# Decoder step with token mixing, retention, cross-attention and an MLP

A Trainium2 kernel in Tile, and a series of changes to it. Each change is traced through the code, then its result is given.

The kernel keeps 320 tokens feature-major in the SBUF tile `X` and streams weight blocks through `stage` slots by DMA in the order of `plan`. Each large product uses high and low `F32R` parts of both operands: `gemm2` and `gemm_tok` issue three matmuls for each 128-row chunk and output bank (two for the stacked bank of `gemm_tok`) into PSUM banks tagged `mm` and `at`, and an `evac` closure moves the sums out on `V` and `A`. Each weight block of such a product pops one list from `late` if there is one, and `hook` places other work, such as norms, retention and attention, at a chosen step inside a later block. Tile orders reads and writes across engines and gives each tagged tile a slot at its first write, once an earlier tile has been released.

## The inputs

The reference program's inputs, by name, type and shape:

~~~text
x_prompt: float32 [1, 256, 1024]
x_sample: float32 [8, 8, 1024]
state_ret: float32 [1, 8, 4, 128, 256]
cache_win_k: float32 [1, 8, 128, 4, 64]
cache_win_v: float32 [1, 8, 128, 4, 64]
cache_mem_k: float32 [2, 8, 256, 4, 256]
cache_mem_v: float32 [2, 8, 256, 4, 256]
mem_prompt: float32 [1, 256, 1024]
g_mix: float32 [2, 1024]
w_in_e: float32 [1, 1024, 5120]
sgu_ln_g: float32 [1, 1024]
sgu_ln_b: float32 [1, 1024]
w_spatial: float32 [1, 4, 128, 128]
b_spatial: float32 [1, 4, 128]
w_out_e: float32 [1, 2048, 1024]
w_qkv_o: float32 [1, 1024, 1536]
b_qkv_o: float32 [1, 1536]
sinks: float32 [1, 16]
w_out_o: float32 [1, 1024, 1024]
b_out_o: float32 [1, 1024]
g_cross: float32 [2, 1024]
g_mem: float32 [2, 1024]
w_mq: float32 [2, 1024, 1024]
w_mk: float32 [2, 1024, 1024]
w_mv: float32 [2, 1024, 1024]
w_mo: float32 [2, 1024, 1024]
g_ffn: float32 [2, 1024]
w_up: float32 [2, 1024, 4096]
w_down: float32 [2, 4096, 1024]
g_final: float32 [1024]
~~~

## The kernel

This version passes the check below. Parts that the changes do not touch are left out, as marked.

~~~python
from contextlib import ExitStack
import numpy as np
import concourse.bass as bass
import concourse.tile as tile
from concourse import mybir
from concourse._compat import with_exitstack
F32 = mybir.dt.float32
F32R = mybir.dt.float32r
I32 = mybir.dt.int32
AF = mybir.ActivationFunctionType
ALU = mybir.AluOpType
AXX = mybir.AxisListType.X
PSUM = bass.MemoryType.PSUM
P = 128
NT = 320
NPR = 256
KC = 8
EPS = 1e-6
NEG = -1.0e30
W2 = 5
JF, JS = 11, 5
CV = {}
# ... lines 23 to 28 left out
CVW = _o
CE = {}
# ... lines 31 to 35 left out
CEW = _o
CSW = max(CEW, 3072)
CO = {}
# ... lines 39 to 42 left out
COW = _o
class InOrder:
    on = False
    def __init__(self, tc, eng):
        self.tc, self.eng = tc, eng
# ... lines 48 to 58 left out
def decoder_step(ctx: ExitStack, tc: tile.TileContext, d, plan):
    nc = tc.nc
    V, A, G, T, S = nc.vector, nc.scalar, nc.gpsimd, nc.tensor, nc.sync
    V, A, G, T = [InOrder(tc, e) for e in (V, A, G, T)]
    pool = ctx.enter_context(tc.tile_pool(name="sb", bufs=1))
    pmm = ctx.enter_context(tc.tile_pool(name="pmm", bufs=1, space=PSUM))
    cnt = [0]
    def sb(shape, tag, bufs=1, dt=F32):
        cnt[0] += 1
        return pool.tile(list(shape), dt, tag=tag, bufs=bufs, name=f"{tag}_{cnt[0]}")
    def bank(kind="mm"):
        cnt[0] += 1
        return pmm.tile([P, 512], F32, tag=kind, bufs=4, name=f"{kind}_{cnt[0]}")
    X = sb([P, KC, NT], "X")
# ... lines 73 to 77 left out
    RBM = sb([P, NPR], "RBM")
    def cvc(name, i=0, n=1):
        o = CV[name][0] + i
        return cv[:, o:o + n]
    V.memset(ones, 1.0)
    A.dma_start(cv, d["cv"])
    WEIGHTS = ("w_in", "w_out_e", "w_qkv", "w_out_o", "w_mq", "w_mk", "w_mv", "w_mo", "w_up", "w_down")
    EXTRA = {("vc", 0, 0, 0): "HH", ("vc", 0, 0, 1): "HL", ("vc", 0, 1, 0): "HH", ("vc", 0, 1, 1): "HL",
             ("vc", 1, 0, 0): "HH", ("vc", 1, 0, 1): "HL", ("vc", 1, 0, 2): "HH", ("vc", 1, 0, 3): "HL", ("mem",): "k8a"}
    at = [0]
    staged, halves = {}, {}
    def stage(i):
        if i not in staged:
            ex = EXTRA.get(plan[i])
            if ex is None:
                staged[i] = sb([P, 2048], "stage", 3)
            elif ex == "k8a":
                staged[i] = sb([P, 2048], ex)
            else:
                staged[i] = sb([P, KC, NT], ex, 2).rearrange("p c t -> p (c t)")[:, :2048]
            if i > 1:
                S.dma_start(staged[i], d["ws"][i])
        return staged[i]
# ... lines 101 to 133 left out
    def ahead_of(*keys):
        for key in keys:
            i = plan.index(key)
            stage(i)
            split(i)
    late = []
    def hook(i, *fs, j=7):
        while len(late) <= i:
            late.append([])
        late[i].extend((j, f) for f in fs)
    def due(todo, j0, j1):
        for j, f in todo:
            if j0 <= j < j1:
                f()
    def gemm2(key, ah, al, n, evac, k0=0, nk=KC, serial=False):
        hl = weights(key)
        todo = late.pop(0) if late else []
        hold = (-1, None) in todo
        if hold:
            late[0].append((JS, lambda: evac(ps)))
        npair = KC // nk
        for pr in range(npair):
            ps = [bank(), bank()]
            for j in range(2 * nk):
                k, oc = (j % nk, j // nk) if serial else (j // 2, j % 2)
                o = k * 256 * npair + (2 * pr + oc) * P
                hi, lo = hl[o // 1024]
                o %= 1024
                T.matmul(ps[oc][:, :n], hi[:, o:o + P], ah[:, k0 + k, :n], start=(k == 0), stop=False)
                T.matmul(ps[oc][:, :n], hi[:, o:o + P], al[:, k0 + k, :n], start=False, stop=False)
                T.matmul(ps[oc][:, :n], lo[:, o:o + P], ah[:, k0 + k, :n], start=False, stop=(k == nk - 1))
                if serial and k == nk - 1:
                    evac(ps[oc:oc + 1], oc)
                due(todo, 2 * nk * pr + j, 2 * nk * pr + j + 1)
            if npair == 1:
                if not hold and not serial:
                    evac(ps)
            else:
                evac(ps, pr)
    def gemm_tok(keys, ah, al, stk, nw, evac):
        nt = 2 if stk is None else 3
        ps = [bank("at" if i == 2 else "mm") for i in range(nt)]
        kper = 2048 // nw
        k = 0
        for key in keys:
            hl = weights(key)
            todo = late.pop(0) if late else []
            for kk in range(kper):
                hi, lo = hl[kk * nw // 1024]
                o = (kk * nw) % 1024
                f, l = (k + kk == 0), (k + kk == KC - 1)
                for tb in range(2):
                    c = slice(tb * P, (tb + 1) * P)
                    T.matmul(ps[tb][:, :nw], ah[:, k + kk, c], hi[:, o:o + nw], start=f, stop=False)
                    T.matmul(ps[tb][:, :nw], ah[:, k + kk, c], lo[:, o:o + nw], start=False, stop=False)
                    T.matmul(ps[tb][:, :nw], al[:, k + kk, c], hi[:, o:o + nw], start=False, stop=l)
                due(todo, kk * 16 // kper, (kk + 1) * 16 // kper)
            if nt == 3:
                for kk in range(kper):
                    hi, lo = hl[kk * nw // 1024]
                    o = (kk * nw) % 1024
                    f, l = (k + kk == 0), (k + kk == KC - 1)
                    T.matmul(ps[2][:, :nw], stk[:, k + kk, :], hi[:, o:o + nw], start=f, stop=False)
                    T.matmul(ps[2][:, :nw], stk[:, k + kk, :], lo[:, o:o + nw], start=False, stop=l)
            k += kper
        evac(ps)
    def gemm_pair(keys, ah, al, n, evacs):
        hl = [weights(key) for key in keys]
        todo = [late.pop(0) if late else [] for _ in keys]
        ps = [bank("at"), bank("at"), bank(), bank()]
        for k in range(KC):
            for i in range(4):
                o = k * 256 + (i % 2) * P
                hi, lo = hl[i // 2][o // 1024]
                o %= 1024
                T.matmul(ps[i][:, :n], hi[:, o:o + P], ah[:, k, :n], start=(k == 0), stop=False)
                T.matmul(ps[i][:, :n], hi[:, o:o + P], al[:, k, :n], start=False, stop=False)
                T.matmul(ps[i][:, :n], lo[:, o:o + P], ah[:, k, :n], start=False, stop=(k == KC - 1))
            due(todo[k // 4], (k % 4) * 4, (k % 4) * 4 + 4)
        for i in range(2):
            evacs[i](ps[2 * i:2 * i + 2])
# ... lines 215 to 222 left out
    def rstd_tok(sq, nb, y, last=None):
# ... lines 224 to 230 left out
        rsqrt_into(y, t, [P, nb])
    def rstd_feat(nb, y, RB, ncol):
        dg = sb([P, 512], "w2", W2)
        pb = bank("at")
        for j in range(nb):
            w = min(P, ncol - j * P)
            V.tensor_scalar(dg[:, j * P:j * P + w], ident[:, P - w:], y[:, j:j + 1], None, op0=ALU.mult)
        T.matmul(pb[:, :ncol], ones, dg[:, :ncol], start=True, stop=True)
        A.activation(RB, pb[:, :ncol], AF.Copy)
    class Norm:
        def __init__(self, gname, tok=False):
            self.g, self.tok = gname, tok
        def square(self, c):
# ... lines 244 to 302 left out
    def fold_sample(ps, w, top):
        a, b = (slice(64, 128), slice(0, 64)) if top else (slice(0, 64), slice(64, 128))
        lo = sb([P, 512], "w2", W2)
        A.activation(lo[a, :w], ps[b, :w], AF.Copy)
        o = sb([P, 512], "w2", W2)
        V.tensor_tensor(o[a, :w], ps[a, :w], lo[a, :w], op=ALU.add)
        return o[a, :w]
    def out(name, i, src):
        G.dma_start(d[name][i], src)
    zt = [None]
    def new_z():
        zt[0] = sb([P, 2080], "Z")
        G.memset(zt[0], 0.0)
    def zdiag(blk, bg):
        o = blk * 256 + bg * 128
        return zt[0][:, o:o + 160].rearrange("p (b x) -> p b x", x=40)[:, :, 0:8]
    def zcols(blk, bg, b):
        o = blk * 256 + bg * 128 + b * 32
        return zt[0][:, o:o + 32]
    class Mem:
        def __init__(self, l):
            self.l = l
# ... lines 325 to 327 left out
        def load(self):
            self.mt = nxt(("mem",)).rearrange("p (c m) -> p c m", c=KC)
        def squares(self, c0):
            if c0 == 0:
# ... lines 332 to 339 left out
        def round(self, c0, n):
# ... lines 341 to 344 left out
            for c in range(c0, c0 + n):
                g = cvc(f"g_mem{self.l}", c)
                A.activation(self.mh[:, c, :NPR], mt[:, c], AF.Copy, scale=g)
                V.scalar_tensor_tensor(self.ml[:, c, :NPR], mt[:, c], g, self.mh[:, c, :NPR].bitcast(F32),
                                       op0=ALU.mult, op1=ALU.subtract)
        def mk(self, g):
            if g == 0:
                self.mkT = sb([P, 2048], "k8a").rearrange("p (c t) -> p c t", c=KC)
            def evac(ps):
                for i in range(2):
                    V.tensor_tensor(self.mkT[:, 2 * g + i], ps[i][:, :NPR], RBM, op=ALU.mult)
            gemm2(("w_mk", self.l, g), self.mh, self.ml, NPR, evac)
            if g == 3:
                out("mem_k", self.l, self.mkT.rearrange("p c m -> p (c m)"))
        def mv(self, b):
            if b == 0:
                self.MV = sb([P, 2048], "k8b").rearrange("p (c t) -> p c t", c=2)
            def evac(ps):
                for mc in range(2):
                    A.activation(self.MV[:, mc, b * 512:(b + 1) * 512], ps[mc], AF.Copy, scale=rsM[:, mc:mc + 1])
            gemm_tok([("w_mv", self.l, b, 0), ("w_mv", self.l, b, 1)], self.mh, self.ml, None, 512, evac)
            if b == 1:
                out("mem_v", self.l, self.MV.rearrange("p c m -> p (c m)"))
    class Cross:
        SC = 1.0 / 16.0
        def __init__(self, l, nm, mem, nxt_norm):
            self.l, self.nm, self.mem, self.nn = l, nm, mem, nxt_norm
            self.ss, self.pp, self.sm, self.rr = {}, {}, {}, {}
        def start(self):
            self.QP = sb([P, 3200], "k10")[:, :2048].rearrange("p (c t) -> p c t", c=KC)
            kk = sb([P, 1024], "k4")
            cc = sb([P, CSW], "cst")
            self.ps_s = kk[:, :512].rearrange("p (c t) -> p c t", c=2)
            self.ot = kk[:, 512:1024].rearrange("p (c t) -> p c t", c=2)
            self.PT = cc[:, :2048].rearrange("p (h c t) -> p h c t", h=4, c=2)
        def mq(self, g):
            def evac(ps):
                for i in range(2):
                    c = 2 * g + i
                    for bg in range(2):
                        o = NPR + bg * 32
                        V.tensor_tensor(zdiag(c, bg),
                                        ps[i][:, o:o + 32].rearrange("p (b t) -> p b t", b=4),
                                        self.nm.RB[:, o:o + 32].rearrange("p (b t) -> p b t", b=4), op=ALU.mult)
                    V.tensor_tensor(self.QP[:, c], ps[i][:, :NPR], self.nm.RB[:, :NPR], op=ALU.mult)
            gemm2(("w_mq", self.l, g), self.nm.h, self.nm.l, NT, evac)
        def kc(self, hp, b):
            if b == 0:
                self.ss[hp] = bank("at")
            kt = nxt(("kc", self.l, hp, b)).rearrange("p (h g c m) -> p h g c m", h=2, g=2, c=2)
            for dc in range(2):
                for h2 in range(2):
                    for bg in range(2):
                        r0 = h2 * 64 + bg * 32
                        T.matmul(self.ss[hp][r0:r0 + 32, :256],
                                 zcols(2 * (2 * hp + h2) + dc, bg, b), kt[:, h2, bg, dc],
                                 start=(b == 0 and dc == 0), stop=(b == 3 and dc == 1))
# ... lines 402 to 409 left out
        def sample_softmax(self, hp):
            self.rr[hp] = sb([P, 1], "c_rr", 2)
            self.softmax(self.ss[hp][:, :256].unsqueeze(1), self.ps_s[:, hp:hp + 1], self.rr[hp], 1)
        def sample_tr(self, hp):
            tp = bank("at")
            for mc in range(2):
                T.transpose(tp[:, mc * P:(mc + 1) * P], self.ps_s[:, hp, mc * P:(mc + 1) * P], ident)
            for mc in range(2):
                for h2 in range(2):
                    for bg in range(2):
                        o = mc * P + h2 * 64 + bg * 32
                        V.tensor_copy(zdiag((2 * hp + h2) * 2 + mc, bg),
                                      tp[:, o:o + 32].rearrange("p (b t) -> p b t", b=4))
        def s1(self, n, hp):
            sp = bank("at")
            for h2 in range(2):
                h = 2 * hp + h2
                for dc in range(2):
                    T.matmul(sp[:, h2 * 256:(h2 + 1) * 256], self.QP[:, 2 * h + dc, n * P:(n + 1) * P],
                             self.mem.mkT[:, 2 * h + dc], start=(dc == 0), stop=(dc == 1))
            pp = sb([P, 512], "w2", W2).rearrange("p (h t) -> p h t", h=2)
            sm = sb([P, 2], "c_sm", 4)
            self.softmax(sp.rearrange("p (h m) -> p h m", h=2), pp, sm, 2)
            for h in range(2):
                V.tensor_scalar(pp[:, h], pp[:, h], sm[:, h:h + 1], None, op0=ALU.mult)
            self.pp[n, hp] = pp
        def s2(self, n, hp):
            pp = self.pp.pop((n, hp))
            tp = bank("at")
            for h2 in range(2):
                for mc in range(2):
                    T.transpose(tp[:, (h2 * 2 + mc) * P:(h2 * 2 + mc + 1) * P], pp[:, h2, mc * P:(mc + 1) * P], ident)
            A.activation(self.PT[:, 2 * hp:2 * hp + 2, :, n * P:(n + 1) * P],
                         tp.rearrange("p (h c q) -> p h c q", h=2, c=2), AF.Copy)
        def vc(self, hp, b):
            if b == 0:
                self.ss[hp] = bank("at")
            vt = nxt(("vc", self.l, hp, b)).rearrange("p (h g c e) -> p h g c e", h=2, g=2, c=2)
            os_ = self.ss[hp]
            for mc in range(2):
                for h2 in range(2):
                    for bg in range(2):
                        r0 = h2 * 64 + bg * 32
                        T.matmul(os_[r0:r0 + 32, :256],
                                 zcols((2 * hp + h2) * 2 + mc, bg, b), vt[:, h2, bg, mc],
                                 start=(b == 0 and mc == 0), stop=(b == 3 and mc == 1))
            if b == 3:
                V.tensor_scalar(self.ot[:, hp], os_[:, :256], self.rr[hp], None, op0=ALU.mult)
        def pv(self, hp):
            if hp == 0:
                self.OH = sb([P, KC, NT], "HH", 2, F32R)
                self.OL = sb([P, KC, NT], "HL", 2, F32R)
            tp = bank("at")
            for dc in range(2):
                T.transpose(tp[:, dc * P:(dc + 1) * P], self.ot[:, hp, dc * P:(dc + 1) * P], ident)
            for h2 in range(2):
                h = 2 * hp + h2
                for dc in range(2):
                    c = 2 * h + dc
                    po = bank("at")
                    for mc in range(2):
                        T.matmul(po[:, :NPR], self.mem.MV[:, mc, c * P:(c + 1) * P], self.PT[:, h, mc],
                                 start=(mc == 0), stop=(mc == 1))
                    A.activation(self.OH[:, c, :NPR], po[:, :NPR], AF.Copy)
                    V.tensor_tensor(self.OL[:, c, :NPR], po[:, :NPR], self.OH[:, c, :NPR].bitcast(F32), op=ALU.subtract)
            c = slice(4 * hp, 4 * hp + 4)
            oh, ol = [t[:, c, NPR:NT].rearrange("p (h d) t -> p h d t", h=2) for t in (self.OH, self.OL)]
            tv = tp[:, :256].rearrange("p (d h t) -> p h d t", d=2, h=2)
            A.activation(oh, tv, AF.Copy)
            V.tensor_tensor(ol, tv, oh.bitcast(F32), op=ALU.subtract)
        def mo(self, kh, g):
            nn = self.nn if kh == 1 else None
            gemm2(("w_mo", self.l, kh, g), self.OH, self.OL, NT,
                  lambda ps, pr: resid(ps, 4 * g + 2 * pr, nn), k0=4 * kh, nk=4)
    def cross(l, nm, mem, nn, ahead):
        c = Cross(l, nm, mem, nn)
        c.start()
        if not ahead:
            hook(2, lambda: in_order(mem.prep, (1,)))
            hook(3, lambda: in_order(mem.prep, (2,)))
        hook(3, lambda: c.kc(0, 0), lambda: c.kc(0, 1))
        if ahead:
            hook(0, lambda: ahead_of(("vc", 1, 0, 2), ("vc", 1, 0, 3)))
        for g in range(4):
            c.mq(g)
        if ahead:
            c.kc(0, 2)
            c.kc(0, 3)
            c.s1(0, 0)
            c.s1(1, 0)
            c.sample_softmax(0)
            c.kc(1, 0)
            c.kc(1, 1)
            c.s2(0, 0)
            c.s1(0, 1)
            c.sample_tr(0)
            c.s2(1, 0)
            c.s1(1, 1)
            c.kc(1, 2)
            c.kc(1, 3)
            c.s2(0, 1)
            c.vc(0, 0)
            c.vc(0, 1)
            c.sample_softmax(1)
            c.s2(1, 1)
            c.vc(0, 2)
            c.vc(0, 3)
            c.sample_tr(1)
        else:
            hook(1, lambda: c.kc(0, 2), lambda: c.kc(0, 3))
            hook(2, lambda: c.sample_softmax(0))
            hook(3, lambda: c.sample_tr(0), lambda: c.kc(1, 0), lambda: c.kc(1, 1))
            for g in range(4):
                mem.mk(g)
            hook(0, lambda: c.s1(0, 0))
            hook(1, lambda: c.kc(1, 2), lambda: c.kc(1, 3), lambda: c.s1(1, 0))
            hook(2, lambda: c.s2(0, 0), lambda: c.sample_softmax(1), lambda: c.s1(0, 1))
            hook(3, lambda: c.vc(0, 0), lambda: c.vc(0, 1), lambda: c.s2(1, 0), lambda: c.s1(1, 1),
                 lambda: c.sample_tr(1))
            mem.mv(0)
            mem.mv(1)
            ahead_of(("vc", 0, 0, 2), ("vc", 0, 0, 3), ("vc", 0, 1, 0), ("vc", 0, 1, 1))
            c.vc(0, 2)
            c.vc(0, 3)
            c.s2(0, 1)
            c.s2(1, 1)
        ahead_of(("vc", l, 1, 0), ("vc", l, 1, 1), ("w_mo", l, 0, 0))
        c.vc(1, 0)
        c.vc(1, 1)
        c.pv(0)
        hook(1, lambda: c.vc(1, 2), lambda: c.vc(1, 3))
        c.mo(0, 0)
        c.mo(0, 1)
        c.pv(1)
# ... lines 544 to 546 left out
    def mlp(l, nm, nn, hook=None):
        HQ = {}
        def up(q):
# ... lines 550 to 552 left out
            for g in range(4):
                def evac(ps, i0=0, g=g):
                    for i in range(len(ps)):
                        c = 2 * g + i0 + i
                        t = sb([P, NT], "t0", 2)
                        V.scalar_tensor_tensor(t, ps[i][:, :NT], 0.0, nm.RB, op0=ALU.max, op1=ALU.mult)
                        s = sb([P, NT], "t1", 3)
                        A.activation(s, t, AF.Square)
                        A.activation(hh[:, c], s, AF.Copy)
                        V.tensor_tensor(hl[:, c], s, hh[:, c].bitcast(F32), op=ALU.subtract)
                gemm2(("w_up", l, q * 4 + g), nm.h, nm.l, NT, evac, serial=(g == 3))
        def down(q):
            hh, hl = HQ.pop(q)
            for g in range(4):
                gemm2(("w_down", l, q, g), hh, hl, NT,
                      lambda ps, i=0, g=g: resid(ps, 2 * g + i, nn if q == 3 else None),
                      serial=(q == 3 and g == 3))
# ... lines 570 to 582 left out
    nm = Norm("g_mix0", True)
    st0, st1 = stage(0), stage(1)
    split(0)
    split(1)
    def part(i, o, w):
        S.dma_start((st0, st1)[i][:, o:o + w], d["ws"][i][:, o:o + w])
    def rows(c, n):
        S.dma_start(X[:, c:c + n], d["x"][:, c * NT:(c + n) * NT])
# ... lines 591 to 596 left out
    for c in range(2, KC, 2):
        rows(c, 2)
        part(0, c * 256, 512)
        part(1, c * 256, 512)
    stage(2)
    S.dma_start(ident, d["ident"])
    ssd = sb([P, NT], "sqt", 2)[:, :P]
    def open_chunk(c):
        nm.chunk(c, sq=False)
        if c < 2 or c % 2 == 0:
            w = 256 if c < 2 else 512
# ... lines 608 to 619 left out
    hook(1, squares, j=15)
    ce = sb([P, CSW], "cst")[:, :CEW]
    def cec(name, i=0, n=None):
        o, w = CE[name]
        return ce[:, o + i:o + (w if n is None else i + n)]
    lnt = sb([P, KC, NT], "HH", 2).rearrange("p a c -> p (a c)")
    lngb = lnt[:, :2048]
    XS = sb([P, KC, NT], "HL", 2, F32R).rearrange("p a c -> p (a c)")[:, :1024]
    XS = XS.rearrange("p (k c) -> p k c", k=KC)
    hook(2, lambda: stacked(nm, XS))
    k10 = sb([P, 3200], "k10")
    QK = k10[:, :2560].rearrange("p (c t) -> p c t", c=8)
    Qf, Kf = QK[:, 0:4], QK[:, 4:8]
    S.dma_start(ce[:, :640], d["ce"][:, :640])
    def rs_first():
        nm.rs = sb([P, 3], "rs", 2)
        rstd_tok(ssq, 3, nm.rs, ssd)
    def rs_second():
        nm.RB = sb([P, NT], "RB", 2)
        rstd_feat(3, nm.rs, nm.RB, NT)
        for n in ("cos", "sin"):
            V.tensor_tensor(cec(n), cec(n), nm.RB, op=ALU.mult)
    def rs_apply():
        for c in range(4):
            V.tensor_tensor(QK[:, c], QK[:, c], nm.RB, op=ALU.mult)
    rot = []
    for qk in range(2):
        for g in range(2):
            def evac(ps, qk=qk, g=g):
                for i in range(2):
                    sw = sb([P, NT], "t0", 2)
                    A.activation(sw[0:64], ps[i][64:128, :NT], AF.Copy)
                    A.activation(sw[64:128], ps[i][0:64, :NT], AF.Copy)
                    a = sb([P, NT], "t1", 3)
                    V.tensor_tensor(a, ps[i][:, :NT], cec("cos"), op=ALU.mult)
                    V.tensor_tensor(sw, sw, cec("sin"), op=ALU.mult)
                    V.tensor_tensor(QK[:, qk * 4 + 2 * g + i], a, sw, op=ALU.add)
            if qk == 0:
                rot.append(evac)
                if g == 1:
                    gemm_pair([("w_in", "fm", 2048 + i * 256) for i in range(2)], nm.h, nm.l, NT, rot)
                    hook(0, rs_first)
                    hook(0, None, j=-1)
                    hook(1, rs_second, j=3)
                    hook(2, rs_apply)
            else:
                gemm2(("w_in", "fm", 2048 + qk * 512 + g * 256), nm.h, nm.l, NT, evac)
            if qk == 1 and g == 0:
                S.dma_start(ce[:, 640:], d["ce"][:, 640:])
                lngb = lngb.rearrange("p (a c) -> p a c", a=2)
    wt = cec("wt").rearrange("p (g t) -> p g t", g=4)
    wts = cec("wd_s").rearrange("p (g t) -> p g t", g=4)
    G.affine_select(out=wt, in_=wt, pattern=[[0, 4], [1, P]], compare_op=ALU.is_ge, fill=0.0,
                    base=0, channel_multiplier=-1)
    G.affine_select(out=wts, in_=wts, pattern=[[0, 4], [1, 64]], compare_op=ALU.is_ge, fill=0.0,
                    base=0, channel_multiplier=-1)
    new_z()
    va = sb([P, KC, NT], "HH", 2).rearrange("p a c -> p (a c)")
    vr = sb([P, KC, NT], "HL", 2).rearrange("p a c -> p (a c)")
    kb8 = sb([P, 2048], "k8b")
    VA = [va[:, 0:1024], va[:, 1024:2048], kb8[:64, 0:1024]]
    VR = [vr[:, 0:1024], vr[:, 1024:2048], kb8[64:128, 0:1024]]
# ... lines 682 to 686 left out
    kz = [va[:, 2048:2560], vr[:, 2048:2560], kb8[64:128, 1280:1792]]
    qxi = cec("xi").rearrange("p (h t) -> p h t", h=4)
    def ret_scores():
        for n in range(2):
            sp = bank("at")
            for h in range(4):
                c = slice(n * P, (n + 1) * P)
                T.matmul(sp[:, h * P:(h + 1) * P], Kf[:, h, c], Qf[:, h, c], start=True, stop=True)
            V.tensor_tensor(scT[n], sp, cec("dec"), op=ALU.mult)
        sp = bank("at")
        for h in range(4):
            T.matmul(sp[64:128, h * 64:(h + 1) * 64], Kf[:, h, NPR:NT], Qf[:, h, NPR:NT], start=True, stop=True)
        V.tensor_tensor(scS, sp[64:128, :256], decs, op=ALU.mult)
        V.tensor_tensor(qxi, Qf[:, :, P:2 * P], qxi, op=ALU.mult)
        xis = cec("xi_s").rearrange("p (h t) -> p h t", h=4)
        for h in range(4):
            for bg in range(2):
                o = bg * 32
                V.tensor_tensor(zdiag(h, bg), Qf[:, h, NPR + o:NPR + o + 32].rearrange("p (b t) -> p b t", b=4),
                                xis[:, h, o:o + 32].rearrange("p (b t) -> p b t", b=4), op=ALU.mult)
    def ret_kz():
        for n in range(3):
            r = slice(0, P) if n < 2 else slice(64, P)
            o = n * P if n < 2 else NT - P
            tp = bank("at")
            for h in range(4):
                T.transpose(tp[:, h * P:(h + 1) * P], Kf[:, h, o:o + P], ident)
            for h in range(4):
                V.tensor_scalar(kz[n][:, h * P:(h + 1) * P], tp[r, h * P:(h + 1) * P],
                                cvc("zeta" if n < 2 else "zeta_s", h)[r], None, op0=ALU.mult)
    hook(3, ret_scores)
    stats = sb([P, 3, 2, 6], "e_st")
    for blk in range(2):
        def evac(ps, blk=blk):
            for tb in range(3):
                w = P if tb < 2 else 64
                o = VA[tb][:, blk * 512:(blk + 1) * 512]
                if tb < 2:
                    A.activation(o, ps[tb], AF.Gelu_apprx_tanh, scale=nm.rs[:, tb:tb + 1])
                else:
                    fs = fold_sample(ps[2], 512, False)
                    A.activation(o, fs, AF.Gelu_apprx_tanh, scale=nm.rs[:64, 2:3])
                V.bn_stats(stats[:w, tb, blk], o)
        gemm_tok([("w_in", "tok", 1024 + blk * 512, kh) for kh in range(2)], nm.h, nm.l, XS, 512, evac)
        if blk == 0:
            S.dma_start(lngb.rearrange("p a c -> p (a c)"), d["lngb"])
    ag = sb([P, 3, 2], "e_ag")
    V.memset(ag, 1.0)
    lt = sb([P, 3], "e_lt")
    lr = sb([P, 3], "e_lr")
    def layer_norm():
        for tb in range(3):
            w = P if tb < 2 else 64
            V.bn_aggr(ag[:w, tb], stats[:w, tb])
        V.tensor_scalar(lt, ag[:, :, 1], EPS, None, op0=ALU.add)
        rsqrt_into(lr, lt, [P, 3])
        for tb in range(3):
            w = P if tb < 2 else 64
            vt = VA[tb]
            V.scalar_tensor_tensor(vt, vt, ag[:w, tb, 0:1], lngb[:w, 0], op0=ALU.subtract, op1=ALU.mult)
            V.scalar_tensor_tensor(vt, vt, lr[:w, tb:tb + 1], lngb[:w, 1], op0=ALU.mult, op1=ALU.add)
        G.dma_start(d["sgu_v"], VA[2])
    hook(1, layer_norm)
    ON = [None]
    ST = ce[:, 0:1024].rearrange("p (h e) -> p h e", h=4)
    oo_t = {}
    def ret_o(n, hp):
        po = bank("at")
        for h2 in range(2):
            h = 2 * hp + h2
            oc = po[:, h2 * 256:(h2 + 1) * 256]
            T.matmul(oc, scT[n][:, h * P:(h + 1) * P], VR[n][:, h * 256:(h + 1) * 256],
                     start=True, stop=(n == 0))
            if n == 1:
                T.matmul(oc, qxi[:, h], ST[:, h], start=False, stop=True)
        ret_rms([po[:, 0:256], po[:, 256:512]], (n, hp))
    def ret_rms(parts, key):
        k = len(parts)
# ... lines 765 to 775 left out
    def ret_tr(n, hp):
        if ON[0] is None:
            ON[0] = sb([P, 3200], "k10")[:, :2560].rearrange("p (c t) -> p c t", c=8)
        oo = oo_t.pop((n, hp))
        tp = bank("at")
        for i in range(2):
            for ec in range(2):
                o = (i * 2 + ec) * P
                T.transpose(tp[:, o:o + P], oo[:, i, ec * P:(ec + 1) * P], ident)
        if n < 2:
            A.activation(ON[0][:, hp * 4:hp * 4 + 4, n * P:(n + 1) * P], tp.rearrange("p (c t) -> p c t", c=4), AF.Copy)
        else:
            for i in range(2):
                A.activation(ON[0][:, i * 4:i * 4 + 4, NPR:NT].rearrange("p (h c) t -> p h c t", h=2),
                             tp[:, i * 256:(i + 1) * 256].rearrange("p (c h t) -> p h c t", c=2, h=2), AF.Copy)
    def ret_state(n, hp):
        psn = bank("at")
        for h2 in range(2):
            h = 2 * hp + h2
            T.matmul(psn[:, h2 * 256:(h2 + 1) * 256], kz[n][:, h * P:(h + 1) * P],
                     VR[n][:, h * 256:(h + 1) * 256], start=True, stop=True)
        if n == 0:
            A.activation(ST[:, 2 * hp:2 * hp + 2], psn.rearrange("p (h e) -> p h e", h=2), AF.Copy)
        else:
            for h2 in range(2):
                h = 2 * hp + h2
                V.scalar_tensor_tensor(ST[:, h], ST[:, h], float(decay[h] ** 128), psn[:, h2 * 256:(h2 + 1) * 256],
                                       op0=ALU.mult, op1=ALU.add)
            if hp == 1:
                G.dma_start(d["ret_p"], ST.rearrange("p h e -> p (h e)"))
    pos = [None, None]
    stk = {}
    def ret_stack(j):
        if j == 0:
            stk["k"] = sb([P, 1024], "k4", 1, F32R).rearrange("p (g e) -> p g e", g=2)
            stk["v"] = sb([P, 2048], "k8a", 1, F32R).rearrange("p (g e) -> p g e", g=2)
            src, dst = kz[2], stk["k"]
        else:
            c = slice((j - 1) * 512, j * 512)
            src, dst = VR[2][:, c], stk["v"][:, :, c]
        hi = sb([P, 512], "w2", W2, F32R)[64:128]
        lo = sb([P, 512], "w2", W2, F32R)[64:128]
        A.activation(hi, src, AF.Copy)
        V.tensor_tensor(lo, src, hi.bitcast(F32), op=ALU.subtract)
        for bg in range(2):
            r = slice(32 * bg, 32 * bg + 32)
            for q in range(4):
                x = (hi, lo, hi, lo)[q] if j == 0 else (hi, hi, lo, lo)[q]
                if q == 3:
                    V.tensor_copy(dst[32 * q:32 * q + 32, bg], x[r].bitcast(F32))
                else:
                    A.activation(dst[32 * q:32 * q + 32, bg], x[r].bitcast(F32), AF.Copy)
    def ret_inner():
        pos[0], pos[1] = bank("at"), bank("at")
        for h in range(4):
            r0, hp = (h % 2) * 64, h // 2
            T.matmul(pos[hp][r0:r0 + 64, :256], scS[:, h * 64:(h + 1) * 64],
                     VR[2][:, h * 256:(h + 1) * 256], start=True, stop=False)
    kms = {}
    def ret_km(i):
# ... lines 836 to 838 left out
    def ret_cross(i):
        st = nxt(("state", i)).rearrange("p (g h e) -> p g h e", g=2, h=4)
        for hp in range(2):
            for h2 in range(2):
                for bg in range(2):
                    r0 = h2 * 64 + bg * 32
                    T.matmul(pos[hp][r0:r0 + 32, :256], zcols(2 * hp + h2, bg, i),
                             st[:, bg, 2 * hp + h2], start=False, stop=(i == 3))
        kms[i] = st
    def ret_upd(i, bg):
        st, km = kms[i], kms.pop((i, bg))
        for hp in range(2):
            psn = bank("at")
            for h2 in range(2):
                h = 2 * hp + h2
                T.matmul(psn[:, h2 * 256:(h2 + 1) * 256], km[:, h * P:(h + 1) * P],
                         stk["v"][:, bg, h * 256:(h + 1) * 256], start=True, stop=True)
            for h2 in range(2):
                h = 2 * hp + h2
                V.scalar_tensor_tensor(st[:, bg, h], st[:, bg, h], float(decay[h] ** 8),
                                       psn[:, h2 * 256:(h2 + 1) * 256], op0=ALU.mult, op1=ALU.add)
        G.dma_start(d["ret_s"][bg * 4 + i], st[:, bg].rearrange("p h e -> p (h e)"))
    side = [
        ret_kz,
        lambda: ret_stack(0),
        lambda: (ret_o(0, 0), ret_state(0, 0)),
        lambda: (ret_o(1, 0), ret_state(1, 0), ret_stack(1)),
        lambda: (ret_tr(0, 0), ret_o(0, 1), ret_state(0, 1)),
        lambda: (ret_tr(1, 0), ret_o(1, 1), ret_state(1, 1)),
        lambda: (ret_tr(0, 1), ret_stack(2), ret_km(0)),
        lambda: (ret_tr(1, 1), ret_inner(), ret_cross(0), ret_upd(0, 0)),
        lambda: (ret_cross(1), ret_upd(1, 0)),
        lambda: (ret_cross(2), ret_upd(2, 0)),
        lambda: (ret_cross(3), ret_rms([pos[0][:, :256], pos[1][:, :256]], (2, 0))),
        lambda: ret_upd(3, 1),
        lambda: ret_tr(2, 0),
    ]
    for i, f in enumerate(side):
# ... lines 877 to 879 left out
    hook(10, lambda: ret_upd(3, 0), j=13)
    for blk in range(2):
        def evac(ps, blk=blk):
            cs = slice(blk * 512, (blk + 1) * 512)
            for tb in range(2):
                A.activation(VR[tb][:, cs], ps[tb], AF.Copy, scale=nm.rs[:, tb:tb + 1])
            fs = fold_sample(ps[2], 512, True)
            V.tensor_scalar(VR[2][:, cs], fs, nm.rs[64:128, 2:3], None, op0=ALU.mult)
        gemm_tok([("w_in", "tok", 3072 + blk * 512, kh) for kh in range(2)], nm.h, nm.l, XS, 512, evac)
    AHh = sb([P, KC, NT], "HH", 2, F32R)
    ALl = sb([P, KC, NT], "HL", 2, F32R)
    bsx = cec("bs").rearrange("p (g t) -> p g t", g=4)
    for g in range(4):
        def evac(ps, i0=0, g=g):
            for i in range(len(ps)):
                c = 2 * g + i0 + i
                z = sb([P, NT], "t0", 2)
                V.tensor_tensor(z, ps[i][:, :NT], nm.RB, op=ALU.mult)
                A.activation(z, z, AF.Gelu_apprx_tanh)
                mp = bank("at")
                for tb in range(2):
                    T.matmul(mp[:, tb * P:(tb + 1) * P], VA[tb][:, c * P:(c + 1) * P], wt[:, g], start=True, stop=True)
                T.matmul(mp[:, NPR:NT], kb8[:, c * P:(c + 1) * P], wts[:, g], start=True, stop=True)
                mix = sb([P, NT], "t2", 1)
                V.tensor_tensor(mix[:, :NPR].rearrange("p (n t) -> p n t", n=2),
                                mp[:, :NPR].rearrange("p (n t) -> p n t", n=2),
                                bsx[:, g:g + 1, 0:P].to_broadcast([P, 2, P]), op=ALU.add)
                V.tensor_tensor(mix[:, NPR:NT].rearrange("p (n t) -> p n t", n=8),
                                mp[:, NPR:NT].rearrange("p (n t) -> p n t", n=8),
                                bsx[:, g:g + 1, P:P + 8].to_broadcast([P, 8, 8]), op=ALU.add)
                V.tensor_tensor(z, z, mix, op=ALU.mult)
                A.activation(AHh[:, c], z, AF.Copy)
                V.tensor_tensor(ALl[:, c], z, AHh[:, c].bitcast(F32), op=ALU.subtract)
        gemm2(("w_in", "fm", g * 256), nm.h, nm.l, NT, evac, serial=(g == 3))
    for g in range(4):
        gemm2(("w_out_e", 0, g), AHh, ALl, NT, lambda ps, g=g: resid(ps, 2 * g, None))
    mem0 = Mem(0)
    hook(1, mem0.load)
# ... lines 918 to 921 left out
    BH = sb([P, KC, NT], "HH", 2, F32R)
    BL = sb([P, KC, NT], "HL", 2, F32R)
    for g in range(4):
        def evac(ps, i0=0, g=g):
            for i in range(len(ps)):
                c = 2 * g + i0 + i
                z = sb([P, NT], "t0", 2)
                V.tensor_tensor(z, ps[i][:, :NT], nm.RB, op=ALU.mult)
                A.activation(z, z, AF.Silu)
                V.tensor_tensor(z, z, ON[0][:, c], op=ALU.mult)
                A.activation(BH[:, c], z, AF.Copy)
                V.tensor_tensor(BL[:, c], z, BH[:, c].bitcast(F32), op=ALU.subtract)
        gemm2(("w_in", "fm", 4096 + g * 256), nm.h, nm.l, NT, evac, serial=(g == 3))
    nc0 = Norm("g_cross0")
# ... lines 936 to 949 left out
    def coc(name):
        o, w = CO[name]
        return co[:, o:o + w]
    XS = stacked(nm, sb([P, KC, P], "k4", 1, F32R))
    QA = sb([P, 3200], "k10").rearrange("p (c t) -> p c t", c=10)
# ... lines 955 to 957 left out
    VW = cst1[:, COW:COW + 768].rearrange("p (b c) -> p b c", b=3)
    bv = coc("bv")
    def qk_group(g):
        def evac(ps):
            za = sb([P, NT], "t0", 2)
            zb = sb([P, NT], "t0", 2)
            V.tensor_tensor(za, ps[0][:, :NT], nm.RB, op=ALU.mult)
            V.tensor_tensor(zb, ps[1][:, :NT], nm.RB, op=ALU.mult)
            ba, bb = cvc("b_qk", 2 * g), cvc("b_qk", 2 * g + 1)
            p = sb([P, NT], "t1", 3)
            q = sb([P, NT], "t1", 3)
            V.scalar_tensor_tensor(p, za, ba, cosw, op0=ALU.add, op1=ALU.mult)
            V.scalar_tensor_tensor(q, zb, bb, sinw, op0=ALU.add, op1=ALU.mult)
            V.tensor_tensor(QA[:, 2 * g], p, q, op=ALU.subtract)
            p = sb([P, NT], "t1", 3)
            q = sb([P, NT], "t1", 3)
            V.scalar_tensor_tensor(p, za, ba, sinw, op0=ALU.add, op1=ALU.mult)
            V.scalar_tensor_tensor(q, zb, bb, cosw, op0=ALU.add, op1=ALU.mult)
            V.tensor_tensor(QA[:, 2 * g + 1], p, q, op=ALU.add)
        gemm2(("w_qkv", g), nm.h, nm.l, NT, evac)
    isc = 0.125
    OH = sb([P, KC, NT], "HH", 2, F32R)
    OL = sb([P, KC, NT], "HL", 2, F32R)
# ... lines 981 to 1118 left out
    qk_group(4)
    def evac(ps):
        for tb in range(2):
            V.scalar_tensor_tensor(VW[:, tb], ps[tb][:, :256], nm.rs[:, tb:tb + 1], bv, op0=ALU.mult, op1=ALU.add)
        fs = fold_sample(ps[2], 256, True)
        V.scalar_tensor_tensor(VW[64:128, 2], fs, nm.rs[64:128, 2:3], bv[64:128], op0=ALU.mult, op1=ALU.add)
# ... lines 1125 to 1219 left out
    def mqk(l):
        return [("w_mq", l, 0), ("w_mq", l, 1)] + \
            [("w_mq", l, 2), ("w_mq", l, 3), ("kc", l, 0, 0), ("kc", l, 0, 1)]
    def mo(l):
        return [("vc", l, 1, 0), ("vc", l, 1, 1), ("w_mo", l, 0, 0), ("w_mo", l, 0, 1), ("vc", l, 1, 2), ("vc", l, 1, 3),
                ("w_mo", l, 1, 0), ("w_mo", l, 1, 1)]
# ... lines 1226 to 1247 left out
def _fm(x):
    n, dm = x.shape
    return np.ascontiguousarray(x.T.reshape(dm // P, P, n).transpose(1, 0, 2))
def _vec(g):
    return g.reshape(-1, P).T
# ... lines 1253 to 1256 left out
def _consts():
    f = np.float32
    pos = np.concatenate([np.arange(256), np.tile(2048 + np.arange(8), 8)])
# ... lines 1260 to 1262 left out
    co = {"cos": np.tile(c, (4, 1)), "sin": np.tile(s, (4, 1))}
# ... lines 1264 to 1277 left out
    ce["xi"] = np.tile(xi.reshape(1, 512), (128, 1))
    xs = np.tile(gam[:, None] ** (t8 + 1.0)[None], (1, 8))
    ce["xi_s"] = np.tile(xs.reshape(1, 256), (128, 1))
    zeta = (gam[None] ** (127.0 - i)[:, None]) * ks
    zs = np.zeros((128, 4))
    zs[64:] = np.tile(gam[None] ** (7.0 - t8)[:, None], (8, 1)) * ks
# ... lines 1284 to 1308 left out
def _out_rows():
    d64 = np.arange(64)
    return np.concatenate([((2 * pr + k2) * 4 + g) * 64 + d64 for pr in range(2) for g in range(4) for k2 in range(2)])
# ... lines 1312 to 1315 left out
    def fm2(w, g):
        return w[:, g * 256:(g + 1) * 256].reshape(8, P, 256).transpose(1, 0, 2).reshape(P, 2048)
    def tok(w, c0, kh):
        return w[kh * 512:(kh + 1) * 512, c0:c0 + 512].reshape(4, P, 512).transpose(1, 0, 2).reshape(P, 2048)
# ... lines 1320 to 1356 left out
def kernel(**inputs):
# ... lines 1358 to 1369 left out
    ce["bs"] = np.tile(np.concatenate([bsp, bsp[:, :8]], 1).reshape(1, -1), (P, 1))
    cols = _qkv_cols()
    bq = a["b_qkv_o"][0]
    co["bv"] = np.tile(bq[1280:][None], (P, 1))
    sk = a["sinks"][0]
    cv = {"b_qk": _vec(bq[cols[:1280]]), "b_out": _vec(a["b_out_o"][0]), "g_final": _vec(a["g_final"]),
          "sink_s": np.repeat(sk, 8)[:, None], "sink_p": np.tile(sk[None], (P, 1)),
# ... lines 1377 to 1381 left out
    arrays = {
# ... lines 1383 to 1388 left out
        "lngb": np.tile(np.concatenate([a["sgu_ln_g"][0], a["sgu_ln_b"][0]])[None], (P, 1)),
# ... lines 1390 to 1396 left out
    d = {n: nc.dram_tensor(n, v.shape, F32, kind="ExternalInput").ap() for n, v in arrays.items()}
    d["ws"] = nc.dram_tensor("ws", (len(plan), P, 2048), F32, kind="ExternalInput").ap()
    for n, s in outs.items():
        d[n] = nc.dram_tensor("o_" + n, s, F32, kind="ExternalOutput").ap()
# ... lines 1401 to 1411 left out
    def unrot(t):
        n = t.shape[2]
        return t.reshape(4, 32, 2, n).transpose(3, 0, 2, 1).reshape(n, 4, 64)
# ... lines 1415 to 1425 left out
~~~

## The check

Each version is built for the chip and then run in the instruction-level simulator with its race detector on. The run must end, and the outputs must be finite and agree with the reference within bounds. A version can fail by a data race (a PSUM bank conflict among them), a semaphore race, a deadlock, NaN or inf, wrong values, a read of memory that it has not written, or a refusal by the build. The simulator fills memory that was never written with NaN and refuses most reads of bytes that still belong to an earlier tile. Tile gives a tile its slot at its first write; tiles of one tag take their slots in the order in which the code first writes them, while other ready work may be reordered; a deadlock over slots is found when the kernel is built.

## Change 1, to the kernel above

This one passes the check and is taken as given; a later change starts from it.

~~~diff
--- before.py
+++ after.py
@@ -373,7 +373,8 @@
         def start(self):
             self.QP = sb([P, 3200], "k10")[:, :2048].rearrange("p (c t) -> p c t", c=KC)
             kk = sb([P, 1024], "k4")
-            cc = sb([P, CSW], "cst")
+            cc = sb([P, CSW], "cst", 1, F32R)
+            self.PL = [cc[:, 2048 + i * 512:2560 + i * 512].rearrange("p (c t) -> p c t", c=2) for i in range(2)]
             self.ps_s = kk[:, :512].rearrange("p (c t) -> p c t", c=2)
             self.ot = kk[:, 512:1024].rearrange("p (c t) -> p c t", c=2)
             self.PT = cc[:, :2048].rearrange("p (h c t) -> p h c t", h=4, c=2)
@@ -439,8 +440,20 @@
             for h2 in range(2):
                 for mc in range(2):
                     T.transpose(tp[:, (h2 * 2 + mc) * P:(h2 * 2 + mc + 1) * P], pp[:, h2, mc * P:(mc + 1) * P], ident)
-            A.activation(self.PT[:, 2 * hp:2 * hp + 2, :, n * P:(n + 1) * P],
-                         tp.rearrange("p (h c q) -> p h c q", h=2, c=2), AF.Copy)
+            tv = tp.rearrange("p (h c q) -> p h c q", h=2, c=2)
+            ph = self.PT[:, 2 * hp:2 * hp + 2, :, n * P:(n + 1) * P]
+            A.activation(ph, tv, AF.Copy)
+            for h2 in range(2):
+                V.tensor_tensor(self.PL[2 * hp + h2][:, :, n * P:(n + 1) * P], tv[:, h2], ph[:, h2].bitcast(F32),
+                                op=ALU.subtract)
+        def values(self, b):
+            if b == 0:
+                vv = [sb([P, KC, NT], t, 1, F32R).rearrange("p a c -> p (a c)") for t in ("XH", "XL")]
+                self.VH, self.VL = [t[:, :2048].rearrange("p (c t) -> p c t", c=2) for t in vv]
+                self.PL += [t[:, 2048:].rearrange("p (c t) -> p c t", c=2) for t in vv]
+            o = slice(b * 512, (b + 1) * 512)
+            A.activation(self.VH[:, :, o], self.mem.MV[:, :, o], AF.Copy)
+            V.tensor_tensor(self.VL[:, :, o], self.mem.MV[:, :, o], self.VH[:, :, o].bitcast(F32), op=ALU.subtract)
         def vc(self, hp, b):
             if b == 0:
                 self.ss[hp] = bank("at")
@@ -468,8 +481,10 @@
                     c = 2 * h + dc
                     po = bank("at")
                     for mc in range(2):
-                        T.matmul(po[:, :NPR], self.mem.MV[:, mc, c * P:(c + 1) * P], self.PT[:, h, mc],
-                                 start=(mc == 0), stop=(mc == 1))
+                        vh, vl = [t[:, mc, c * P:(c + 1) * P] for t in (self.VH, self.VL)]
+                        T.matmul(po[:, :NPR], vh, self.PT[:, h, mc], start=(mc == 0), stop=False)
+                        T.matmul(po[:, :NPR], vh, self.PL[h][:, mc], start=False, stop=False)
+                        T.matmul(po[:, :NPR], vl, self.PT[:, h, mc], start=False, stop=(mc == 1))
                     A.activation(self.OH[:, c, :NPR], po[:, :NPR], AF.Copy)
                     V.tensor_tensor(self.OL[:, c, :NPR], po[:, :NPR], self.OH[:, c, :NPR].bitcast(F32), op=ALU.subtract)
             c = slice(4 * hp, 4 * hp + 4)
@@ -496,10 +511,12 @@
             c.kc(0, 2)
             c.kc(0, 3)
             c.s1(0, 0)
+            c.values(0)
             c.s1(1, 0)
             c.sample_softmax(0)
             c.kc(1, 0)
             c.kc(1, 1)
+            c.values(1)
             c.s2(0, 0)
             c.s1(0, 1)
             c.sample_tr(0)
@@ -527,7 +544,9 @@
             hook(3, lambda: c.vc(0, 0), lambda: c.vc(0, 1), lambda: c.s2(1, 0), lambda: c.s1(1, 1),
                  lambda: c.sample_tr(1))
             mem.mv(0)
+            hook(1, lambda: c.values(0), j=1)
             mem.mv(1)
+            c.values(1)
             ahead_of(("vc", 0, 0, 2), ("vc", 0, 0, 3), ("vc", 0, 1, 0), ("vc", 0, 1, 1))
             c.vc(0, 2)
             c.vc(0, 3)
~~~

## Change 2, to the kernel above

~~~diff
--- before.py
+++ after.py
@@ -697,7 +697,7 @@
         for h in range(4):
             T.matmul(sp[64:128, h * 64:(h + 1) * 64], Kf[:, h, NPR:NT], Qf[:, h, NPR:NT], start=True, stop=True)
         V.tensor_tensor(scS, sp[64:128, :256], decs, op=ALU.mult)
-        V.tensor_tensor(qxi, Qf[:, :, P:2 * P], qxi, op=ALU.mult)
+        G.tensor_tensor(qxi, Qf[:, :, P:2 * P], qxi, op=ALU.mult)
         xis = cec("xi_s").rearrange("p (h t) -> p h t", h=4)
         for h in range(4):
             for bg in range(2):
@@ -714,7 +714,8 @@
             for h in range(4):
                 V.tensor_scalar(kz[n][:, h * P:(h + 1) * P], tp[r, h * P:(h + 1) * P],
                                 cvc("zeta" if n < 2 else "zeta_s", h)[r], None, op0=ALU.mult)
-    hook(3, ret_scores)
+    hook(2, ret_scores)
+    hook(3, ret_kz)
     stats = sb([P, 3, 2, 6], "e_st")
     for blk in range(2):
         def evac(ps, blk=blk):
~~~

The change computes `qxi` on `G`, hooks `ret_scores` one weight block earlier, and hooks `ret_kz` in its former place while `side` keeps its own `ret_kz` entry. Two things are to be checked: whether `rs_apply` has finished with `QK` before `ret_scores` reads it at the new place, and whether both runs of `ret_kz` read an intact `Kf` and leave `kz` correct for its readers.

`rs_apply` is hooked at index 2 after `gemm_pair`, and the two `gemm2` calls for `qk == 1` pop two lists, so its list then heads `late`. With the new hooks `late` holds `rs_apply`, nothing, `ret_scores`, `ret_kz`; the two `gemm_tok` calls pop these four, one per key. The last `QK` chunks are written by `evac` inside and at the end of the second `gemm2`. `ret_scores` is therefore traced two keys after `rs_apply`, and Tile makes its reads wait for those writes. On `G`, `qxi` and `Qf` are both SBUF slices, of `ce` and `k10`.

`ret_kz` transposes `Kf` into an `at` bank and multiplies by `zeta` into `kz`. It never reads `kz`, so a second run stores the same values. `Kf` lies in `k10`, which has one slot; its next tile, `ON[0]`, is first written by `ret_tr` in the fifth entry of `side`, after the first entry, `ret_kz`, and gets the slot only once the old readers are done. The `kz` columns lie outside `VA` and `VR`. `vr`, now first written here, sits beside `XS` in the two `HL` slots. `ret_stack(0)` and `ret_state` follow both writes.

Verdict: it passes the check.

Result: the version passed the check.

## Change 3, on top of change 1

~~~diff
--- before.py
+++ after.py
@@ -716,7 +716,7 @@
         for h in range(4):
             T.matmul(sp[64:128, h * 64:(h + 1) * 64], Kf[:, h, NPR:NT], Qf[:, h, NPR:NT], start=True, stop=True)
         V.tensor_tensor(scS, sp[64:128, :256], decs, op=ALU.mult)
-        V.tensor_tensor(qxi, Qf[:, :, P:2 * P], qxi, op=ALU.mult)
+        G.tensor_tensor(qxi, Qf[:, :, P:2 * P], qxi, op=ALU.mult)
         xis = cec("xi_s").rearrange("p (h t) -> p h t", h=4)
         for h in range(4):
             for bg in range(2):
@@ -733,7 +733,8 @@
             for h in range(4):
                 V.tensor_scalar(kz[n][:, h * P:(h + 1) * P], tp[r, h * P:(h + 1) * P],
                                 cvc("zeta" if n < 2 else "zeta_s", h)[r], None, op0=ALU.mult)
-    hook(3, ret_scores)
+    hook(2, ret_scores)
+    hook(3, ret_kz)
     stats = sb([P, 3, 2, 6], "e_st")
     for blk in range(2):
         def evac(ps, blk=blk):
@@ -747,8 +748,6 @@
                     A.activation(o, fs, AF.Gelu_apprx_tanh, scale=nm.rs[:64, 2:3])
                 V.bn_stats(stats[:w, tb, blk], o)
         gemm_tok([("w_in", "tok", 1024 + blk * 512, kh) for kh in range(2)], nm.h, nm.l, XS, 512, evac)
-        if blk == 0:
-            S.dma_start(lngb.rearrange("p a c -> p (a c)"), d["lngb"])
     ag = sb([P, 3, 2], "e_ag")
     V.memset(ag, 1.0)
     lt = sb([P, 3], "e_lt")
~~~

The change computes `qxi` on `G`, hooks `ret_scores` earlier, adds a hook for `ret_kz` beside its entry in `side`, and removes the `lngb` load after the first `gemm_tok` block. Two things are to be checked: whether both runs of `ret_kz` read an intact `Kf` and leave `kz` correct for its readers, and whether `lngb` holds `d["lngb"]` when `layer_norm` reads it.

In the version it starts from, `late` holds only the list of `rs_apply` when the new hooks are placed, so the four keys of the two `gemm_tok` calls pop `rs_apply`, nothing, `ret_scores` and `ret_kz`. Both runs of `ret_kz` read `Kf` in the single `k10` slot, which `ON[0]` takes only at `ret_tr(0, 0)`, four entries after `ret_kz` in `side`. Neither run reads `kz`, so the second stores the same products again. `qxi` on `G` uses SBUF operands only. This place holds.

`lngb` is the first 2048 columns of `lnt`, an `HH` tile. The removed `S.dma_start(lngb.rearrange("p a c -> p (a c)"), d["lngb"])` was its load. The statement left in the loop, `lngb = lngb.rearrange("p (a c) -> p a c", a=2)`, makes a view and moves no bytes, and `va` is a separate `HH` tile.

`hook(1, layer_norm)` still runs, two keys later. For `tb = 0` its first `V.scalar_tensor_tensor` takes `lngb[:w, 0]`, 1024 columns on 128 partitions, as an operand. Those bytes were never written, and a chip would multiply by whatever lay there.

Verdict: it reads memory that it has not written, or goes out of bounds.

Result: the version read memory that it had not written, or went out of bounds.

~~~text
RuntimeError: Attempt to read data for sbuf tensor HH_25_151 (id: 29) accessed memory that's uninitialized
~~~

## Change 4, to the kernel above

~~~diff
--- before.py
+++ after.py
@@ -728,8 +728,6 @@
                     A.activation(o, fs, AF.Gelu_apprx_tanh, scale=nm.rs[:64, 2:3])
                 V.bn_stats(stats[:w, tb, blk], o)
         gemm_tok([("w_in", "tok", 1024 + blk * 512, kh) for kh in range(2)], nm.h, nm.l, XS, 512, evac)
-        if blk == 0:
-            S.dma_start(lngb.rearrange("p a c -> p (a c)"), d["lngb"])
     ag = sb([P, 3, 2], "e_ag")
     V.memset(ag, 1.0)
     lt = sb([P, 3], "e_lt")
@@ -859,8 +857,8 @@
                                        psn[:, h2 * 256:(h2 + 1) * 256], op0=ALU.mult, op1=ALU.add)
         G.dma_start(d["ret_s"][bg * 4 + i], st[:, bg].rearrange("p h e -> p (h e)"))
     side = [
-        ret_kz,
         lambda: ret_stack(0),
+        lambda: None,
         lambda: (ret_o(0, 0), ret_state(0, 0)),
         lambda: (ret_o(1, 0), ret_state(1, 0), ret_stack(1)),
         lambda: (ret_tr(0, 0), ret_o(0, 1), ret_state(0, 1)),
~~~

The change removes the `lngb` load after the first `gemm_tok` block, takes `ret_kz` out of `side`, moves `ret_stack(0)` into the first entry, and puts an empty entry second. Two things are to be checked: whether `lngb` holds `d["lngb"]` when `layer_norm` reads it, and whether every `kz` tile is written before `ret_stack(0)` and `ret_state` read it.

`lngb` is a view of the first 2048 columns of `lnt`, an `HH` tile, and the removed `S.dma_start` after block 0 filled it from `d["lngb"]`. In the loop above, `lngb = lngb.rearrange("p (a c) -> p a c", a=2)` only reshapes the view. `hook(1, layer_norm)` is untouched: under the second key of the next `gemm_tok` its `V.scalar_tensor_tensor` reads `lngb[:w, 0]` as the scale and then `lngb[:w, 1]` as the shift, each 1024 columns wide. Writes to `va` go to another `HH` tile, so these reads find memory that was never written. A chip would use stale bytes as scale and shift.

`side` was the list that ran `ret_kz`; the diff drops that entry and puts `lambda: None` second. `ret_stack(0)` then reads `kz[2]`, and `ret_state` reads `kz[0]` and `kz[1]`, without their products. This is a second fault. The read of `lngb` fails the version by itself; the lines that hook the entries of `side` are left out, so the printed code does not settle which of the two faults is met first, and both are reads of bytes that were never written.

Verdict: it reads memory that it has not written, or goes out of bounds.

Result: the version read memory that it had not written, or went out of bounds.

~~~text
RuntimeError: Attempt to read data for sbuf tensor HH_25_151 (id: 29) accessed memory that's uninitialized
~~~
